# A change to a kernel

A Trainium2 kernel in Tile for eight cores. Each change is traced through the code before it is run; then its result is given, and at the end why.

## The inputs

From the reference program:

~~~python
D_MODEL = 1024
BATCH = 1
SEQ = 256
DEPTH = 2
HEAD_DIM = 64
A_HEADS = 4
A_WIDTH = A_HEADS * HEAD_DIM
B_WIDTH = 256
SHORT_CONV = 3
C_WIDTH = 256
CONF_CONV = 31
D_Q_HEADS = 8
D_KV_HEADS = 2
D_GROUP = D_Q_HEADS // D_KV_HEADS
D_WIDTH = D_Q_HEADS * HEAD_DIM
D_KV_WIDTH = D_KV_HEADS * HEAD_DIM
WINDOW = 128
Q_BLOCK = 128
N_BRANCH = 4
REL_BUCKETS = 32
REL_MAX_DIST = 128
PLE_DIM = 256
D_FF = 2816
EPS = 1e-6
NEG_INF = -1e30
A_QKV_END = 3 * A_WIDTH
A_F_END = A_QKV_END + A_HEADS
B_END = A_F_END + 3 * B_WIDTH
C_END = B_END + 2 * C_WIDTH
D_END = C_END + D_WIDTH + 2 * D_KV_WIDTH
N_IN = D_END + N_BRANCH * D_MODEL
kernel_name = 'hybrid_gated_parallel_mixer'
_drawn_inputs = setup_float32
def setup_float32(seed: int = 0) -> dict:
    key = jax.random.key(0)
    ks = iter(jax.random.split(key, 48))
    def nrm(shape, scale):
        return scale * jax.random.normal(next(ks), shape, jnp.float32)
    def gain(shape):
        return 1.0 + nrm(shape, 0.05)
    D, F = D_MODEL, D_FF
    return {
        'x': nrm((BATCH, SEQ, D), 1.0),
        'p': nrm((DEPTH, BATCH, SEQ, PLE_DIM), 1.0),
        'ffn1_norm_pre': gain((DEPTH, D)),
        'ffn1_w_gu': nrm((DEPTH, D, 2 * F), D ** -0.5),
        'ffn1_w_down': nrm((DEPTH, F, D), F ** -0.5),
        'ffn1_norm_post': gain((DEPTH, D)),
        'mix_norm_pre': gain((DEPTH, D)),
        'w_in': nrm((DEPTH, D, N_IN), D ** -0.5),
        'b_forget': 3.0 + nrm((DEPTH, A_HEADS), 1.0),
        'b_gate': nrm((DEPTH, N_BRANCH * D), 0.1),
        'conv_short': nrm((DEPTH, SHORT_CONV, B_WIDTH), SHORT_CONV ** -0.5),
        'conv_dw': nrm((DEPTH, CONF_CONV, C_WIDTH), CONF_CONV ** -0.5),
        'conv_dw_bias': nrm((DEPTH, C_WIDTH), 0.02),
        'conv_ln_gain': gain((DEPTH, C_WIDTH)),
        'conv_ln_bias': nrm((DEPTH, C_WIDTH), 0.02),
        'attn_sinks': nrm((DEPTH, D_Q_HEADS), 0.5),
        'rel_bias': nrm((REL_BUCKETS, D_Q_HEADS), 0.5),
        'w_br_a': nrm((DEPTH, A_WIDTH, D), A_WIDTH ** -0.5),
        'w_br_b': nrm((DEPTH, B_WIDTH, D), B_WIDTH ** -0.5),
        'w_br_c': nrm((DEPTH, C_WIDTH, D), C_WIDTH ** -0.5),
        'w_br_d': nrm((DEPTH, D_WIDTH, D), D_WIDTH ** -0.5),
        'w_o': nrm((DEPTH, D, D), D ** -0.5),
        'mix_norm_post': gain((DEPTH, D)),
        'ffn2_norm_pre': gain((DEPTH, D)),
        'ffn2_w_gu': nrm((DEPTH, D, 2 * F), D ** -0.5),
        'ffn2_w_down': nrm((DEPTH, F, D), F ** -0.5),
        'ffn2_norm_post': gain((DEPTH, D)),
        'ple_norm_gate': gain((DEPTH, D)),
        'w_ple_gate': nrm((DEPTH, D, D), D ** -0.5),
        'w_ple': nrm((DEPTH, PLE_DIM, D), PLE_DIM ** -0.5),
        'ple_norm_post': gain((DEPTH, D)),
    }
def setup_float32(seed=0):
    import zlib
    import numpy as np
    out = dict(_drawn_inputs(seed))
    spreads = {}
    factors = {'conv_dw_bias': 2.863, 'conv_ln_bias': 6.015, 'attn_sinks': 8.0, 'ple_norm_gate': 6.13}
    for name, (base, spread) in spreads.items():
        noise = np.random.default_rng([zlib.crc32(name.encode()), seed]).standard_normal(out[name].shape)
        drawn = base * np.exp(spread * noise) if base else spread * noise
        out[name] = __import__('jax').numpy.asarray(drawn.astype(out[name].dtype))
    for name, factor in factors.items():
        out[name] = (out[name] * factor).astype(out[name].dtype)
    return out
def setup_inputs():
    return {k: jnp.asarray(v).astype(jnp.bfloat16) for k, v in setup_float32(0).items()}
~~~

## The kernel

This version passes the check below.

~~~python
import math
import numpy as np
import ml_dtypes
import concourse.bass as bass
from concourse import mybir
BF = mybir.dt.bfloat16
F32 = mybir.dt.float32
I32 = mybir.dt.int32
ALU = mybir.AluOpType
AF = mybir.ActivationFunctionType
AX = mybir.AxisListType
ALL = ("core_a", "core_b", "hbm")
D = 1024
FL = 352
A_F = 768
B0 = 772
C0 = B0 + 768
D0 = C0 + 512
G0 = D0 + 768
EPS = 1e-6
NEG = -1e30
MAGIC = 0x5F3759DF
QK1, QK2, T3, T4, GT, VF = 0, 128, 256, 384, 416, 928
WIN_N = 928 + 97
def input_shard_spec():
    return {
        "ffn1_w_down": (None, ALL, None),
        "ffn2_w_down": (None, ALL, None),
        "w_o": (None, ALL, None),
        "w_br_a": (None, None, ALL),
        "w_br_b": (None, None, ALL),
        "w_br_c": (None, None, ALL),
        "w_br_d": (None, None, ALL),
        "attn_sinks": (None, ALL),
        "rel_bias": (None, ALL),
        "conv_short": (None, None, ALL),
        "conv_dw": (None, None, ALL),
        "conv_dw_bias": (None, ALL),
    }
def _consts():
    ident = np.eye(128, dtype=np.float32)
    j = np.arange(128)[:, None]
    kk = np.arange(256)[None, :]
    tri = (j <= kk).astype(np.float32)
    q = np.arange(128)[:, None]
    k = np.arange(128)[None, :]
    mask = np.where(k <= q, 0.0, NEG).astype(np.float32)
    dm = np.tile(np.eye(32, dtype=np.float32), (4, 1))
    oh = np.zeros((128, 384), dtype=np.float32)
    for i in range(383):
        dist = 255 - i
        if 0 <= dist < 128:
            if dist < 16:
                b = dist
            else:
                val = np.float32(np.log(np.float32(dist) / np.float32(16.0))) / np.float32(math.log(128 / 16)) * np.float32(16)
                b = min(16 + int(val), 31)
            oh[b, i] = 1.0
        else:
            oh[32, i] = NEG
    oh[32, 383] = NEG
    return np.concatenate([ident, tri, mask, dm, oh], axis=1).astype(ml_dtypes.bfloat16)
def kernel(tc, ins, outs):
    nc = tc.nc
    V, S, P, T, SP = nc.vector, nc.scalar, nc.gpsimd, nc.tensor, nc.sync
    GROUPS = [list(range(8))]
    out = outs[0]
    from contextlib import ExitStack
    ctx = ExitStack()
    cst = ctx.enter_context(tc.tile_pool(name="cst", bufs=1))
    wp = ctx.enter_context(tc.tile_pool(name="wp", bufs=1))
    ap2 = ctx.enter_context(tc.tile_pool(name="act", bufs=1))
    hp = ctx.enter_context(tc.tile_pool(name="hp", bufs=2))
    sm = ctx.enter_context(tc.tile_pool(name="sm", bufs=4))
    pb = ctx.enter_context(tc.tile_pool(name="pb", bufs=6, space=bass.MemoryType.PSUM))
    pq = ctx.enter_context(tc.tile_pool(name="pq", bufs=2, space=bass.MemoryType.PSUM))
    dr = ctx.enter_context(tc.tile_pool(name="dr", bufs=1, space=bass.MemoryType.DRAM))
    def bank():
        return pb.tile([128, 512], F32, name="bank")
    def small():
        return pq.tile([128, 512], F32, name="sbank")
    pid = SP.partition_id()
    S.preload_act_table_set("natural_log_exp_and_others")
    xs = cst.tile([32, 1024], BF, name="xs")
    for h in range(2):
        SP.dma_start(out=xs[16 * h:16 * h + 16, :], in_=ins["x"][0, bass.ds(pid * 16 + 128 * h, 16), :])
    tab = nc.inline_tensor(_consts(), name="ktab")
    cid = cst.tile([128, 128], BF, name="cid")
    S.dma_start(out=cid[:], in_=tab[:, 0:128])
    grow0 = cst.tile([16, 128], BF, name="grow0")
    S.dma_start(out=grow0[:], in_=ins["ffn1_norm_pre"].rearrange("l (c p) -> (l c) p", p=128))
    ident = cid[:]
    cn = cst.tile([128, 928], BF, name="cn")
    tri, cmask = cn[:, 128:384], cn[:, 384:512]
    dmask, onehot = cn[:, 512:544], cn[:, 544:928]
    wgu, wdn, win, wbr, wo, wpg, wpl = {}, {}, {}, {}, {}, {}, {}
    bulk = []
    def ld(out, in_):
        d = SP.dma_start(out=out, in_=in_)
        if len(bulk) >= 6:
            tc.add_manual_dep(d.ins, bulk[-2].ins.name,
                              mybir.DependencyInfo(mybir.DependencyClass.Sync, mybir.DependencyReason.DATA),
                              reason="pace the weight stream")
        bulk.append(d)
    def load_gu(f, L):
        t = wp.tile([128, 8, 768], BF, name=f"wgu{f}{L}", tag="wgu", bufs=3)
        P.memset(t[:, :, 352:384], 0.0)
        P.memset(t[:, :, 736:768], 0.0)
        src = ins[f"ffn{f}_w_gu"][L].rearrange("(k p) n -> p k n", p=128)
        for o, c in ((0, 0), (384, 2816)):
            for q in range(2):
                ld(t[:, 4 * q:4 * q + 4, o:o + 352], src[:, 4 * q:4 * q + 4, bass.ds(pid * FL + c, FL)])
        wgu[f, L] = t
    def load_dn(f, L):
        t = wp.tile([128, 3, 1024], BF, name=f"wdn{f}{L}", tag="wdn", bufs=3)
        P.memset(t[96:128, 2, :], 0.0)
        src = ins[f"ffn{f}_w_down"][L]
        ld(t[:, 0:2, :], src[0:256, :].rearrange("(k p) n -> p k n", p=128))
        ld(t[0:96, 2, :], src[256:352, :])
        wdn[f, L] = t
    def load_win(L):
        t = wp.tile([128, 8, WIN_N], BF, name=f"win{L}", tag="win")
        src = ins["w_in"][L].rearrange("(k p) n -> p k n", p=128)
        def lw(dst, n, off):
            ld(t[:, :, dst:dst + n], src[:, :, bass.ds(off, n)])
        lw(T3, 32, pid * 32 + C0)
        lw(T3 + 32, 32, pid * 32 + (C0 + 256))
        lw(T3 + 64, 32, pid * 32 + (B0 + 256))
        lw(T3 + 96, 32, pid * 32 + (B0 + 512))
        lw(QK1, 64, pid * 64 + D0)
        lw(QK1 + 64, 64, (pid // 2) * 64)
        lw(QK2, 64, (pid // 4) * 64 + (D0 + 512))
        lw(QK2 + 64, 64, (pid // 2) * 64 + 256)
        lw(VF, 64, (pid // 4) * 64 + (D0 + 640))
        lw(VF + 64, 32, pid * 32 + 512)
        lw(VF + 96, 1, (pid // 2) + A_F)
        lw(T4, 32, pid * 32 + B0)
        for b in range(4):
            for q in range(2):
                ld(t[:, 4 * q:4 * q + 4, GT + 128 * b:GT + 128 * b + 128],
                   src[:, 4 * q:4 * q + 4, bass.ds(pid * 128 + (G0 + 1024 * b), 128)])
        win[L] = t
    def load_mix(L):
        t = wp.tile([128, 10, 128], BF, name=f"wbr{L}")
        ld(t[:, 0:4, :], ins["w_br_d"][L].rearrange("(q b) n -> q b n", b=4))
        ld(t[:, 4:6, :], ins["w_br_a"][L].rearrange("(q b) n -> q b n", b=2))
        ld(t[:, 6:8, :], ins["w_br_b"][L].rearrange("(q b) n -> q b n", b=2))
        ld(t[:, 8:10, :], ins["w_br_c"][L].rearrange("(q b) n -> q b n", b=2))
        wbr[L] = t
        t = wp.tile([128, 1024], BF, name=f"wo{L}")
        ld(t[:], ins["w_o"][L])
        wo[L] = t
    def load_pg(L):
        t = wp.tile([128, 8, 1024], BF, name=f"wpg{L}")
        src = ins["w_ple_gate"][L].rearrange("(k p) n -> p k n", p=128)
        for q in range(8):
            ld(t[:, q:q + 1, :], src[:, q:q + 1, :])
        wpg[L] = t
    def load_pl(L):
        t = wp.tile([128, 2, 1024], BF, name=f"wpl{L}")
        src = ins["w_ple"][L].rearrange("(k p) n -> p k n", p=128)
        for q in range(2):
            ld(t[:, q:q + 1, :], src[:, q:q + 1, :])
        wpl[L] = t
    load_gu(1, 0)
    load_dn(1, 0)
    PD = P
    PD.dma_start(out=cn[:, 128:928], in_=tab[:, 128:928])
    grow = cst.tile([128, 128], BF, name="grow")
    gnames = ["ffn1_norm_pre", "ffn1_norm_post", "mix_norm_pre", "mix_norm_post",
              "ffn2_norm_pre", "ffn2_norm_post", "ple_norm_gate", "ple_norm_post"]
    for i, nme in enumerate(gnames):
        PD.dma_start(out=grow[16 * i:16 * i + 16, :], in_=ins[nme].rearrange("l (c p) -> (l c) p", p=128))
    srow = cst.tile([32, 128], BF, name="srow")
    V.memset(srow[:], 0.0)
    for L in range(2):
        SP.dma_start(out=srow[4 * L:4 * L + 4, :],
                     in_=ins["b_gate"][L, :].rearrange("(b n) -> b n", b=4)[:, bass.ds(pid * 128, 128)])
        PD.dma_start(out=srow[8 + 8 * L:8 + 8 * L + 7, :].rearrange("g (j c) -> g j c", j=4),
                     in_=ins["conv_dw"][L, 0:28, :].rearrange("(g j) c -> g j c", j=4))
        PD.dma_start(out=srow[8 + 8 * L + 7:8 + 8 * L + 8, 0:96].rearrange("g (j c) -> g j c", j=3),
                     in_=ins["conv_dw"][L, 28:31, :].rearrange("(g j) c -> g j c", j=3))
        PD.dma_start(out=srow[24 + L:25 + L, 0:96].rearrange("g (j c) -> g j c", j=3),
                     in_=ins["conv_short"][L:L + 1, :, :])
    PD.dma_start(out=srow[26:28, 0:32], in_=ins["conv_dw_bias"][:, :])
    lng = cst.tile([128, 2, 2, 2], BF, name="lng")
    PD.dma_start(out=lng[:, 0], in_=ins["conv_ln_gain"].rearrange("l (q b) -> q l b", b=2))
    PD.dma_start(out=lng[:, 1], in_=ins["conv_ln_bias"].rearrange("l (q b) -> q l b", b=2))
    r4 = cst.tile([1, 4], BF, name="r4")
    PD.dma_start(out=r4[:, 0:2], in_=ins["attn_sinks"].rearrange("l o -> o l"))
    SP.dma_start(out=r4[:, 2:4], in_=ins["b_forget"].rearrange("l h -> h l")[bass.ds(pid // 2, 1), :])
    rel = cst.tile([33, 1], BF, name="rel")
    PD.dma_start(out=rel[0:32, :], in_=ins["rel_bias"][:, :])
    ps_ = cst.tile([32, 2, 256], BF, name="ps_")
    for L in range(2):
        for h in range(2):
            SP.dma_start(out=ps_[16 * h:16 * h + 16, L, :], in_=ins["p"][L, 0, bass.ds(pid * 16 + 128 * h, 16), :])
    load_win(0)
    load_mix(0)
    load_gu(2, 0)
    load_dn(2, 0)
    load_pl(0)
    load_pg(0)
    load_gu(1, 1)
    load_dn(1, 1)
    load_win(1)
    load_mix(1)
    load_gu(2, 1)
    load_dn(2, 1)
    load_pl(1)
    load_pg(1)
    ones = cst.tile([128, 128], BF, name="ones")
    V.memset(ones[:], 1.0)
    onesD = cst.tile([128, 128], BF, name="onesD")
    V.memset(onesD[:], 1.0 / 256)
    V.memset(rel[32:33, :], 1.0)
    gt = cst.tile([128, 8, 2, 8], F32, name="gt")
    g0 = cst.tile([128, 16], F32, name="g0")
    pt0 = small()
    T.matmul(pt0[:, 0:16], lhsT=grow0[:], rhs=cid[0:16, 0:16], start=True, stop=True)
    V.tensor_copy(g0[:], pt0[:, 0:16])
    def gain(i, L):
        if i == 0:
            return g0[:, 8 * L:8 * L + 8].unsqueeze(2).broadcast_to([128, 8, 16])
        return gt[:, i, L, :].unsqueeze(2).broadcast_to([128, 8, 16])
    epsb = cst.tile([128, 1], F32, name="epsb")
    V.memset(epsb[:], EPS)
    def rstd(sq, n=16):
        s = small()
        for c in range(8):
            T.matmul(s[:, 0:n], lhsT=ones[:], rhs=sq[:, c, :], start=(c == 0), stop=(c == 7))
        l = sm.tile([128, n], F32, name=f"rs_l{n}")
        S.activation(l[:], s[:, 0:n], AF.Ln, scale=1.0 / D, bias=epsb[:])
        r = sm.tile([128, n], F32, name=f"rs_r{n}")
        S.activation(r[:], l[:], AF.Exp, scale=-0.5)
        return r
    def sigmoid(dst, e, l):
        S.activation(l, e, AF.Ln, bias=1.0)
        S.activation(dst, l, AF.Exp, scale=-1.0)
    def bc(r, n=16):
        return r[:].unsqueeze(1).broadcast_to([128, 8, n])
    def ag(h, dst, src, pattern="R p f -> S p R f", sizes=None, stream=None):
        with tc.collective(replica_groups=GROUPS, shared_outs=[dst], sems=1, stream=stream or f"h{h}") as cc:
            (recv,) = cc.sems
            inc = cc.remote_dma_broadcast_einops(dst, src, remote_sem=recv, repeat=pattern, sizes=sizes)
            cc.wait_inc(recv, inc, acquire=[dst])
    def a2a(h, dst, src):
        with tc.collective(replica_groups=GROUPS, shared_outs=[dst], sems=1, stream=f"h{h}") as cc:
            (recv,) = cc.sems
            inc = cc.remote_dma_broadcast_einops(dst, src, remote_sem=recv, rearrange="R p S f -> S p R f")
            cc.wait_inc(recv, inc, acquire=[dst])
    hs = [None, None]
    def pre_norm(h, gi, L):
        hv = hs[h]
        sq = ap2.tile([128, 8, 16], BF, name=f"sq{h}")
        S.activation(sq[:], hv[:], AF.Square)
        hg = ap2.tile([128, 8, 16], F32, name=f"hg{h}")
        V.tensor_tensor(hg[:], hv[:], gain(gi, L), ALU.mult)
        r = rstd(sq)
        u = ap2.tile([128, 8, 16], BF, name=f"u{h}")
        V.tensor_tensor(u[:], hg[:], bc(r), ALU.mult)
        return u
    def gather_u(h, u):
        U = ap2.tile([128, 8, 8, 16], BF, name=f"U{h}", tag=f"U{h}")
        ag(h, U[:].rearrange("p r c t -> p r (c t)"), u[:].rearrange("p c t -> p (c t)"))
        return U
    def reduce_post(h, src, gi, L):
        rv = ap2.tile([128, 8, 128], BF, name=f"rv{h}", tag=f"rv{h}")
        a2a(h, rv[:], src[:].rearrange("p s c t -> p s (c t)"))
        f = small()
        for r in range(8):
            T.matmul(f[:, 0:128], lhsT=ident, rhs=rv[:, r, :], start=(r == 0), stop=(r == 7))
        fv = f[:, 0:128].rearrange("p (c t) -> p c t", c=8)
        sq = ap2.tile([128, 8, 16], BF, name=f"sq{h}")
        S.activation(sq[:], fv, AF.Square)
        fg = ap2.tile([128, 8, 16], F32, name=f"hg{h}")
        V.tensor_tensor(fg[:], fv, gain(gi, L), ALU.mult)
        r = rstd(sq)
        t = ap2.tile([128, 8, 16], F32, name=f"pt{h}")
        V.tensor_tensor(t[:], fg[:], bc(r), ALU.mult)
        hn = hp.tile([128, 8, 16], F32, name=f"h{h}")
        V.tensor_tensor(hn[:], hs[h][:], t[:], ALU.add)
        hs[h] = hn
    def evac_parts(h, banks):
        sA = ap2.tile([128, 8, 8, 16], BF, name=f"sA{h}", tag=f"sA{h}")
        for i, b in enumerate(banks):
            src = b[:].rearrange("p (c s t) -> p s c t", c=4, s=8)
            dst = sA[:, :, 4 * i:4 * i + 4, :]
            if i == 0:
                S.copy(dst, src)
            else:
                V.tensor_copy(dst, src)
        return sA
    def ffn(h, U, f, L):
        wg, wd = wgu[f, L], wdn[f, L]
        gb, ub = bank(), bank()
        for m in range(3):
            for k in range(8):
                T.matmul(gb[:, 128 * m:128 * m + 128], lhsT=wg[:, k, 128 * m:128 * m + 128], rhs=U[:, :, k, :],
                         start=(k == 0), stop=(k == 7))
        e = ap2.tile([128, 384], F32, name=f"th{h}", tag=f"th{h}")
        S.activation(e[:], gb[:, 0:384], AF.Exp, scale=-1.0)
        t1 = ap2.tile([128, 384], F32, name=f"t1{h}", tag=f"t1{h}")
        sigmoid(e[:], e[:], t1[:])
        V.tensor_tensor(t1[:], e[:], gb[:, 0:384], ALU.mult)
        for m in range(3):
            for k in range(8):
                T.matmul(ub[:, 128 * m:128 * m + 128], lhsT=wg[:, k, 384 + 128 * m:512 + 128 * m], rhs=U[:, :, k, :],
                         start=(k == 0), stop=(k == 7))
        hid = ap2.tile([128, 3, 128], BF, name=f"hid{h}")
        V.tensor_tensor(hid[:].rearrange("p m t -> p (m t)"), t1[:], ub[:, 0:384], ALU.mult)
        banks = [bank(), bank()]
        for m in range(8):
            dst = banks[m // 4][:, 128 * (m % 4):128 * (m % 4) + 128]
            for k in range(3):
                T.matmul(dst, lhsT=wd[:, k, 128 * m:128 * m + 128], rhs=hid[:, k, :], start=(k == 0), stop=(k == 2))
        return evac_parts(h, banks)
    xp = small()
    for c in range(8):
        T.matmul(xp[:, 32 * c:32 * c + 32], lhsT=xs[:, 128 * c:128 * c + 128], rhs=cid[0:32, 0:32], start=True, stop=True)
    for h in range(2):
        t = hp.tile([128, 8, 16], F32, name=f"h{h}")
        V.tensor_copy(t[:], xp[:, 0:256].rearrange("p (c x) -> p c x", c=8)[:, :, 16 * h:16 * h + 16])
        hs[h] = t
    Us = []
    for h in range(2):
        Us.append(gather_u(h, pre_norm(h, 0, 0)))
    pt = small()
    T.matmul(pt[:, 0:128], lhsT=grow[:], rhs=ident, start=True, stop=True)
    gv = gt[:].rearrange("p n l c -> p n (l c)")
    ptv = pt[:, 0:128].rearrange("p (n m) -> p n m", n=8)
    V.tensor_copy(gv, ptv)
    V.tensor_scalar(gv[:, 1:2], ptv[:, 1:2], 0.5, None, ALU.mult)
    V.tensor_scalar(gv[:, 5:6], ptv[:, 5:6], 0.5, None, ALU.mult)
    st = cst.tile([128, 32], F32, name="st")
    pt = small()
    T.matmul(pt[:, 0:32], lhsT=srow[:], rhs=cid[0:32, 0:32], start=True, stop=True)
    V.tensor_copy(st[:], pt[:, 0:32])
    V.tensor_scalar(st[:, 0:8], pt[:, 0:8], -1.0, None, ALU.mult)
    cdw, csh = [], []
    for L in range(2):
        t = cst.tile([128, 8, 32], BF, name=f"cdw{L}")
        for g in range(8):
            V.tensor_scalar(t[:, g, :], dmask, st[:, 8 + 8 * L + g:9 + 8 * L + g], None, ALU.mult)
        cdw.append(t)
        t = cst.tile([96, 32], BF, name=f"csh{L}")
        V.tensor_scalar(t[:], cn[0:96, 512:544], st[0:96, 24 + L:25 + L], None, ALU.mult)
        csh.append(t)
    lnn = cst.tile([128, 2, 2, 2], F32, name="lnn")
    V.tensor_scalar(lnn[:], lng[:], -1.0, None, ALU.mult)
    lnp = cst.tile([128, 2, 2, 2], F32, name="lnp")
    V.tensor_copy(lnp[:], lng[:])
    sc4 = cst.tile([128, 4], F32, name="sc4")
    pt = small()
    T.matmul(pt[:, 0:4], lhsT=ones[0:1, :], rhs=r4[:], start=True, stop=True)
    V.tensor_copy(sc4[:], pt[:, 0:4])
    relb = cst.tile([33, 128], BF, name="relb")
    V.tensor_copy(relb[:], rel[:].broadcast_to([33, 128]))
    pt = small()
    T.matmul(pt[:, 0:384], lhsT=relb[:], rhs=cn[0:33, 544:928], start=True, stop=True)
    tz = cst.tile([128, 384], BF, name="tz")
    V.tensor_copy(tz[:], pt[:, 0:384])
    scr = dr.tile([128 * 384], BF, name="scr")
    SP.dma_start(out=scr[:].rearrange("(q i) -> q i", i=384), in_=tz[:])
    bm = []
    toe = scr[0:127 * 383 + 383].rearrange("(q i) -> q i", i=383) if False else None
    base = cst.tile([128, 256], BF, name="bmb")
    SP.dma_start(out=base[:], in_=scr[127:127 + 128 * 383].rearrange("(q i) -> q i", i=383)[:, 0:256])
    for L in range(2):
        t = cst.tile([128, 257], BF, name=f"bm{L}")
        V.tensor_copy(t[:, 0:256], base[:])
        V.tensor_copy(t[:, 256:257], sc4[:, L:L + 1])
        bm.append(t)
    pT = cst.tile([128, 2, 2, 32], BF, name="pT")
    pt = small()
    for L in range(2):
        for k in range(2):
            o = 32 * (2 * L + k)
            T.matmul(pt[:, o:o + 32], lhsT=ps_[:, L, 128 * k:128 * k + 128], rhs=cid[0:32, 0:32], start=True, stop=True)
    V.tensor_copy(pT[:].rearrange("p l k t -> p (l k t)"), pt[:, 0:128])
    pn = []
    def ple_proj(L):
        b = bank()
        for m in range(8):
            for k in range(2):
                T.matmul(b[:, 32 * m:32 * m + 32], lhsT=wpl[L][:, k, 128 * m:128 * m + 128], rhs=pT[:, L, k, :],
                         start=(k == 0), stop=(k == 1))
        bv = b[:, 0:256].rearrange("p (c t) -> p c t", c=8)
        sq = ap2.tile([128, 8, 32], BF, name="sqp")
        S.activation(sq[:], bv, AF.Square)
        pg = ap2.tile([128, 8, 32], F32, name="pgp")
        V.tensor_tensor(pg[:], bv, gt[:, 7, L, :].unsqueeze(2).broadcast_to([128, 8, 32]), ALU.mult)
        r = rstd(sq, 32)
        t = cst.tile([128, 8, 32], F32, name=f"pn{L}")
        V.tensor_tensor(t[:], pg[:], bc(r, 32), ALU.mult)
        pn.append(t)
    upad = []
    for h in range(2):
        t = cst.tile([128, 8, 32], BF, name=f"upad{h}")
        P.memset(t[:], 0.0)
        upad.append(t)
    x4s, x3s = [], []
    for L in range(2):
        t = cst.tile([128, 288], BF, name=f"x4{L}")
        P.memset(t[:], 0.0)
        x4s.append(t)
        t = cst.tile([96, 264], BF, name=f"x3{L}")
        P.memset(t[:], 0.0)
        x3s.append(t)
    def mixer_in(h, U, L, st8):
        w = win[L]
        x4, x3 = x4s[L], x3s[L]
        qb, gb, vb = bank(), bank(), bank()
        for (o, c0, m, pofs) in ((0, QK1, 128, 0), (128, QK2, 128, 0), (256, T3, 128, 0), (384, T4, 32, 96)):
            for k in range(8):
                T.matmul(qb[pofs:pofs + m, o:o + 128], lhsT=w[:, k, c0:c0 + m], rhs=U[:, :, k, :],
                         start=(k == 0), stop=(k == 7))
        uc = ap2.tile([128, 8, 128], BF, name=f"uc{h}", tag=f"rv{h}")
        V.tensor_copy(uc[:].rearrange("p c (r t) -> p c r t", r=8), U[:].rearrange("p r c t -> p c r t"))
        for k in range(8):
            T.matmul(vb[:, 0:97], lhsT=uc[:, k, :], rhs=w[:, k, VF:VF + 97], start=(k == 0), stop=(k == 7))
        eb = ap2.tile([32, 2, 128], F32, name=f"eb{h}")
        S.activation(eb[:, 0, :], qb[32:64, 256:384], AF.Exp, scale=-1.0)
        sigmoid(eb[:, 0, :], eb[:, 0, :], eb[:, 1, :])
        for j in range(4):
            c = 128 * h - j + 30
            V.tensor_tensor(x4[32 * j:32 * j + 32, c:c + 128], eb[:, 0, :], qb[0:32, 256:384], ALU.mult)
        cb = small()
        for g in range(8):
            T.matmul(cb[0:32, 0:128], lhsT=cdw[L][:, g, :], rhs=x4[:, 128 * h + 4 * g:128 * h + 4 * g + 128],
                     start=(g == 0), stop=(g == 7))
        yc = ap2.tile([32, 128], BF, name=f"yc{h}")
        V.tensor_scalar(yc[:], cb[0:32, 0:128], st[0:32, 26 + L:27 + L], None, ALU.add)
        Yc = ap2.tile([128, 2, 128], BF, name=f"Yc{h}")
        ag(h, Yc[:], yc[:], "R (p b) t -> S (R p) b t", dict(b=2))
        cgs = ap2.tile([32, 128], F32, name=f"cgs{h}")
        S.copy(cgs[:], qb[64:96, 256:384])
        for j in range(3):
            c = 128 * h - j + 2
            V.tensor_tensor(x3[32 * j:32 * j + 32, c:c + 128], cgs[:], qb[96:128, 256:384], ALU.mult)
        qT = ap2.tile([128, 128], BF, name=f"qT{h}")
        S.activation(qT[:], qb[:, 0:128], AF.Copy, scale=0.125)
        kT = ap2.tile([128, 128], BF, name=f"kT{h}")
        S.copy(kT[:], qb[:, 128:256])
        vt = ap2.tile([128, 96], BF, name=f"vt{h}")
        V.tensor_copy(vt[:], vb[:, 0:96])
        bgs = ap2.tile([128, 128], F32, name=f"bgs{h}")
        S.copy(bgs[96:128, :], qb[96:128, 384:512])
        yT = ap2.tile([128, 128], BF, name=f"yT{h}")
        b3 = small()
        T.matmul(b3[96:128, 0:128], lhsT=csh[L][:], rhs=x3[:, 128 * h:128 * h + 128], start=True, stop=True)
        V.tensor_tensor(yT[96:128, :], b3[96:128, 0:128], bgs[96:128, :], ALU.mult)
        nz = sm.tile([128, 1], F32, name="lf_z")
        V.tensor_scalar(nz[:], vb[:, 96:97], sc4[:, 2 + L:3 + L], -1.0, ALU.add, ALU.mult)
        zm = sm.tile([128, 1], F32, name="lf_m")
        V.scalar_tensor_tensor(zm[:], nz[:], -1.0, nz[:], ALU.mult, ALU.min)
        e = sm.tile([128, 1], F32, name="lf_e")
        S.activation(e[:], zm[:], AF.Exp)
        y = sm.tile([128, 1], F32, name="lf_y")
        S.activation(y[:], e[:], AF.Ln, bias=1.0)
        nlf = sm.tile([128, 1], F32, name="lf_n")
        V.scalar_tensor_tensor(nlf[:], nz[:], 0.0, y[:], ALU.max, ALU.add)
        lh = ap2.tile([128, 2, 128], BF, name=f"lh{h}")
        V.tensor_scalar(lh[:, 0, :], ones[:], nlf[:], None, ALU.mult)
        V.scalar_tensor_tensor(lh[:, 1, :], ones[:], nlf[:], lh[:, 0, :], ALU.mult, ALU.subtract)
        st8["kT", h], st8["vt", h], st8["lh", h] = kT, vt, lh
        for m in range(4):
            for k in range(8):
                T.matmul(gb[:, 128 * m:128 * m + 128], lhsT=w[:, k, GT + 128 * m:GT + 128 * m + 128], rhs=U[:, :, k, :],
                         start=(k == 0), stop=(k == 7))
        gth = ap2.tile([128, 4, 128], BF, name=f"gth{h}")
        ge = ap2.tile([128, 2, 512], F32, name="ge")
        nk = 128 * (h + 1)
        sd, sa = bank(), bank()
        T.matmul(sd[:, 0:nk + 1], lhsT=ident, rhs=bm[L][:, 256 - nk:257], start=True, stop=False)
        for j in range(h + 1):
            T.matmul(sd[:, 128 * j:128 * j + 128], lhsT=qT[0:64, :], rhs=st8["kT", j][0:64, :], start=False, stop=(j == h))
        for j in range(h + 1):
            for hl in range(2):
                T.matmul(sa[:, 128 * j:nk], lhsT=st8["lh", j][:, hl, :], rhs=tri[:, 0:nk - 128 * j],
                         start=(j == 0 and hl == 0), stop=False)
        T.matmul(sa[:, nk - 128:nk], lhsT=ident, rhs=cmask, start=False, stop=False)
        for j in range(h + 1):
            T.matmul(sa[:, 128 * j:128 * j + 128], lhsT=qT[64:128, :], rhs=st8["kT", j][64:128, :], start=False, stop=(j == h))
        yb = small()
        for (br, s, n) in (("d", sd, nk + 1), ("a", sa, nk)):
            mx = sm.tile([128, 1], F32, name="mx")
            V.tensor_reduce(mx[:], s[:, 0:n], AX.X, ALU.max, negate=True)
            pr = ap2.tile([128, 257], BF, name=f"pr{br}")
            ssum = sm.tile([128, 1], F32, name="ssum")
            S.activation(pr[:, 0:n], s[:, 0:n], AF.Exp, bias=mx[:], accum_out=ssum[:])
            ri = sm.tile([128, 1], F32, name="ri")
            V.reciprocal(ri[:], ssum[:])
            pn_ = ap2.tile([128, 256], BF, name=f"pn{br}")
            V.tensor_scalar(pn_[:, 0:nk], pr[:, 0:nk], ri[:], None, ALU.mult)
            pt_ = small()
            for j in range(h + 1):
                T.matmul(pt_[:, 128 * j:128 * j + 128], lhsT=pn_[:, 128 * j:128 * j + 128], rhs=ident, start=True, stop=True)
            pts = ap2.tile([128, 256], BF, name=f"pts{br}")
            if br == "d":
                S.copy(pts[:, 0:nk], pt_[:, 0:nk])
            else:
                V.tensor_copy(pts[:, 0:nk], pt_[:, 0:nk])
            p0, m, vo = (0, 64, 0) if br == "d" else (64, 32, 64)
            yb = small()
            for j in range(h + 1):
                T.matmul(yb[p0:p0 + m, 0:128], lhsT=st8["vt", j][:, vo:vo + m], rhs=pts[:, 128 * j:128 * j + 128],
                         start=(j == 0), stop=(j == h))
            V.tensor_copy(yT[p0:p0 + m, :], yb[p0:p0 + m, 0:128])
        Yd = ap2.tile([128, 8, 128], BF, name=f"Yd{h}")
        with tc.collective(replica_groups=GROUPS, shared_outs=[Yd[:]], sems=1, stream=f"h{h}") as cc:
            (recv,) = cc.sems
            inc = cc.remote_dma_broadcast_einops(Yd[:, 6:8, :], yT[96:128, :], remote_sem=recv,
                                                 repeat="R (p b) t -> S (R p) b t", sizes=dict(b=2))
            inc += cc.remote_dma_broadcast_einops(Yd[:, 0:4, :], yT[0:64, :], remote_sem=recv,
                                                  repeat="R (p b) t -> S (R p) b t", sizes=dict(b=4))
            inc += cc.remote_dma_broadcast_einops(Yd[:, 4:6, :], yT[64:96, :], remote_sem=recv,
                                                  repeat="R (p b) t -> S (R p) b t", sizes=dict(b=2))
            cc.wait_inc(recv, inc, acquire=[Yd[:]])
        for m in range(4):
            S.activation(ge[:, 0, 128 * m:128 * m + 128], gb[:, 128 * m:128 * m + 128], AF.Exp,
                         bias=st[:, 4 * L + m:4 * L + m + 1], scale=-1.0)
        sigmoid(gth[:].rearrange("p g t -> p (g t)"), ge[:, 0, :], ge[:, 1, :])
        mu = small()
        for s in range(2):
            T.matmul(mu[:, 0:128], lhsT=onesD[:], rhs=Yc[:, s, :], start=(s == 0), stop=(s == 1))
        xc = ap2.tile([128, 2, 128], F32, name=f"xc{h}")
        V.tensor_tensor(xc[:], Yc[:], mu[:, 0:128].unsqueeze(1).broadcast_to([128, 2, 128]), ALU.subtract)
        sqc = ap2.tile([128, 2, 128], BF, name=f"sqc{h}")
        S.activation(sqc[:], xc[:], AF.Square)
        vr = small()
        for s in range(2):
            T.matmul(vr[:, 0:128], lhsT=onesD[:], rhs=sqc[:, s, :], start=(s == 0), stop=(s == 1))
        rb = ap2.tile([128, 128], F32, name=f"rb{h}")
        S.activation(rb[:], vr[:, 0:128], AF.Ln, bias=epsb[:])
        S.activation(rb[:], rb[:], AF.Exp, scale=-0.5)
        V.tensor_tensor(xc[:], xc[:], rb[:].unsqueeze(1).broadcast_to([128, 2, 128]), ALU.mult)
        ec = ap2.tile([128, 2, 256], F32, name="ec")
        zc = ap2.tile([128, 2, 128], F32, name=f"zc{h}", tag=f"th{h}")
        for s in range(2):
            S.activation(ec[:, 0, 128 * s:128 * s + 128], xc[:, s, :], AF.Exp,
                         scale=lnn[:, 0, L, s:s + 1], bias=lnn[:, 1, L, s:s + 1])
            V.tensor_scalar(zc[:, s, :], xc[:, s, :], lnp[:, 0, L, s:s + 1], lnp[:, 1, L, s:s + 1], ALU.mult, ALU.add)
        sigmoid(ec[:, 0, :], ec[:, 0, :], ec[:, 1, :])
        yc2 = ap2.tile([128, 2, 128], BF, name=f"yc2{h}")
        V.tensor_tensor(yc2[:].rearrange("p s t -> p (s t)"), ec[:, 0, :], zc[:].rearrange("p s t -> p (s t)"), ALU.mult)
        return gth, Yd, yc2
    def mixer_out(h, L, gth, Yd, yc2):
        bb = bank()
        wb = wbr[L]
        for (g, lst) in ((2, [(8, yc2[:, 0, :]), (9, yc2[:, 1, :])]),
                         (0, [(4, Yd[:, 4, :]), (5, Yd[:, 5, :])]),
                         (1, [(6, Yd[:, 6, :]), (7, Yd[:, 7, :])]),
                         (3, [(i, Yd[:, i, :]) for i in range(4)])):
            for i, (wi, rhs) in enumerate(lst):
                T.matmul(bb[:, 128 * g:128 * g + 128], lhsT=wb[:, wi, :], rhs=rhs, start=(i == 0), stop=(i == len(lst) - 1))
        m4 = ap2.tile([128, 4, 128], BF, name=f"m4{h}", tag=f"t1{h}")
        V.tensor_tensor(m4[:], gth[:], bb[:].rearrange("p (g t) -> p g t", g=4), ALU.mult)
        m2 = ap2.tile([128, 2, 128], BF, name=f"m2{h}")
        V.tensor_tensor(m2[:], m4[:, 0:2, :], m4[:, 2:4, :], ALU.add)
        m1 = ap2.tile([128, 128], BF, name=f"m1{h}")
        V.tensor_tensor(m1[:], m2[:, 0, :], m2[:, 1, :], ALU.add)
        banks = [bank(), bank()]
        for m in range(8):
            T.matmul(banks[m // 4][:, 128 * (m % 4):128 * (m % 4) + 128], lhsT=wo[L][:, 128 * m:128 * m + 128], rhs=m1[:],
                     start=True, stop=True)
        return evac_parts(h, banks)
    def ple(h, L):
        u = pre_norm(h, 6, L)
        up = upad[h]
        V.tensor_copy(up[:, :, 0:16], u[:])
        b = bank()
        for j in range(4):
            for k in range(8):
                T.matmul(b[32 * j:32 * j + 32, 0:256], lhsT=up[:, k, :], rhs=wpg[L][:, k, 256 * j:256 * j + 256],
                         start=(k == 0), stop=(k == 7), tile_position=(0, 32 * j))
        tg = ap2.tile([128, 256], BF, name=f"tg{h}")
        pe = ap2.tile([128, 2, 256], F32, name=f"pe{h}")
        S.activation(pe[:, 0, :], b[:, 0:256], AF.Exp, scale=-1.0)
        sigmoid(tg[:], pe[:, 0, :], pe[:, 1, :])
        tb = small()
        for e in range(2):
            T.matmul(tb[:, 128 * e:128 * e + 128], lhsT=tg[:, 128 * e:128 * e + 128], rhs=ident, start=True, stop=True)
        t = ap2.tile([128, 8, 16], F32, name=f"pt{h}")
        tv = tb[:, 0:256].rearrange("p (e j t) -> p e j t", e=2, j=4)
        for e in range(2):
            V.tensor_tensor(t[:].rearrange("p (j e) t -> p e j t", e=2)[:, e], tv[:, e, :, 0:16],
                                   pn[L][:, :, 16 * h:16 * h + 16].rearrange("p (j e) t -> p e j t", e=2)[:, e], ALU.mult)
        hn = hp.tile([128, 8, 16], F32, name=f"h{h}")
        V.tensor_tensor(hn[:], hs[h][:], t[:], ALU.add)
        hs[h] = hn
    for L in range(2):
        st8 = {}
        for h in range(2):
            if L > 0:
                Us[h] = gather_u(h, pre_norm(h, 0, L))
        for h in range(2):
            sA = ffn(h, Us[h], 1, L)
            reduce_post(h, sA, 1, L)
            Us[h] = gather_u(h, pre_norm(h, 2, L))
        for h in range(2):
            got = mixer_in(h, Us[h], L, st8)
            sA = mixer_out(h, L, *got)
            reduce_post(h, sA, 3, L)
            Us[h] = gather_u(h, pre_norm(h, 4, L))
        ple_proj(L)
        for h in range(2):
            sA = ffn(h, Us[h], 2, L)
            reduce_post(h, sA, 5, L)
            ple(h, L)
    for h in range(2):
        hb = ap2.tile([128, 8, 16], BF, name=f"hb{h}")
        V.tensor_copy(hb[:], hs[h][:])
        ob = [bank(), bank()]
        for c in range(8):
            T.matmul(ob[c // 4][0:16, 128 * (c % 4):128 * (c % 4) + 128], lhsT=hb[:, c, :], rhs=ident, start=True, stop=True)
        ot = ap2.tile([16, 1024], BF, name=f"ot{h}", tag=f"sA{h}")
        S.copy(ot[:, 0:512], ob[0][0:16, :])
        V.tensor_copy(ot[:, 512:1024], ob[1][0:16, :])
        O = ap2.tile([128, 1024], BF, name=f"O{h}", tag=f"U{h}")
        ag(h, O[:], ot[:], "R t f -> S (R t) f")
        SP.dma_start(out=out[0, 128 * h:128 * h + 128, :], in_=O[:])
    ctx.close()
~~~

## The check

Each version is built for the chip and then run in the instruction-level simulator with its race detector on. The run must end, and the outputs must be finite and agree with the reference within bounds. A version can fail by a data race, a semaphore race, a deadlock, NaN or inf, wrong values, a read of memory that it has not written, or a refusal by the build. The simulator fills memory that was never written with NaN and refuses most reads of bytes that still belong to an earlier tile. Tile gives a tile its slot at its first write; tiles of one tag take their slots in the order in which the code first writes them, while other ready work may be reordered; a deadlock over slots is found when the kernel is built.

## Change 1, to the kernel above

~~~diff
--- before.py
+++ after.py
@@ -79,6 +79,8 @@
         return pb.tile([128, 512], F32, name="bank")
     def small():
         return pq.tile([128, 512], F32, name="sbank")
+    blk = tc.block(name="net", schedule_with_timeline_sim=True)
+    blk.__enter__()
     pid = SP.partition_id()
     S.preload_act_table_set("natural_log_exp_and_others")
     xs = cst.tile([32, 1024], BF, name="xs")
@@ -620,4 +622,5 @@
         O = ap2.tile([128, 1024], BF, name=f"O{h}", tag=f"U{h}")
         ag(h, O[:], ot[:], "R t f -> S (R t) f")
         SP.dma_start(out=out[0, 128 * h:128 * h + 128, :], in_=O[:])
+    blk.__exit__(None, None, None)
     ctx.close()
~~~

### Trace

1. Hunk 1, after `def small()`: adds `blk = tc.block(name="net", schedule_with_timeline_sim=True)` and `blk.__enter__()`. Hunk 2, after the final store loop: adds `blk.__exit__(None, None, None)` before `ctx.close()`. No tile, shape, tag, `bufs`, index, collective or operand is edited. The candidate effect is instruction order inside the block.

2. Nesting. The eight pools are entered through `ctx` before `blk`, and `blk` exits before `ctx.close()`. The block therefore closes inside the pools. `pid`, the act table preload and every tile are created inside it and used inside it, so no tile crosses out. How the builder implements this block is left out and is not guessed at.

3. Is any accumulation broken by a new TensorE order? In `ffn`, `gb` holds three groups in one bank: m=0 at columns 0:128, m=1 at 128:256, m=2 at 256:384. Weights come in halves, k 0..3 and k 4..7. If m=1, k=0 (`start=(k == 0)`) were moved in front of m=0, k=4 while the second half was in flight, the clear would cover the whole bank on those quadrants. The Trainium skill's PSUM page says m=0 would then overwrite its partial sum. Test: Tile tracks overlap by bank, and two TensorE instructions on one bank keep queue order. m=0, k=7 therefore stays ahead of m=1, k=0. The same order covers `qb`, the middle group m=4 in the output banks, and the last one m=7. Closed by bank-level dependencies, provided the block keeps them.

4. `sd` in the mixer, h=1: nk=256. The bias matmul writes 0:257 with start=True, then j=0 writes 0:128 and j=1 writes 128:256, both start=False. Their order is held by overlap with the bias write. `sa` starts with j=0, hl=0 over 0:256, and later matmuls overlap it.

5. Can `small()` deadlock, with two slots? First writes of tag `sbank` keep code order. The outer `yb = small()` in the mixer is never written, so it takes no slot. In the branch loop, `pt_` takes one and the inner `yb` another; `pt_` is read by `pts` before `yb` is written. For general reordering, take the earliest unissued instruction in code order. Its slot can be held only by earlier tiles of the same tag, whose accessors all precede it, or code order itself would be infeasible. So it can proceed.

6. Same question for `bank`, six slots. Mixer h=0 writes qb, vb, gb, sd, sa, then bb: six. The two output banks need two releases. `qb` is last read by the `bgs` copy and `vb` by `nz`, both in front of those writes in code. The argument of step 5 holds again, last trip included (`ob` needs two).

7. Single-slot SBUF tags. `U0` is rewritten by the next gather or by `O`; its readers are earlier in code. `uc` shares `rv0` with the receive buffer; `uc` is read by the eight `vb` matmuls before `a2a` fills `rv0`. Remote writers on other cores are the hard case: `shared_outs=[dst]` declares the buffer to the collective, and `acquire=[dst]` orders local readers behind arrival. Nothing there rests on code distance.

8. Semaphores. Each collective has `sems=1` on stream `h0` or `h1`. All cores build one program, with only `pid` dynamic, so a moved collective moves alike on every core. The mixer's three broadcasts sum `inc` on one `recv` and wait once for the total; they may finish in any order.

9. Ordinary DMAs. `scr` is written from `tz` and read back into `base` at offset 127. The skill's DMA page says queues give no order here, so a semaphore is required; Tile tracks the DRAM tile's write and read. The paced stream adds a dependency from load n to load n-2, always backward, so these edges alone form no cycle.

10. Unwritten reads: `x4`, `x3` and `upad` are memset whole and then partly rewritten. The memsets overlap the matmul reads and vector writes, so they stay first. `srow` is memset before its partial DMAs, overlapping them. `x4s[L]` is shared by both h: h=0 reads columns up to 0+28+127=155, and h=1 writes from 128-3+30=155. That overlap is tracked as a write after a read, so order stays.

11. Weighing: no data dependency is removed and each reordering tried is closed by a tracked dependency. The riskiest new freedom is another group's `start` in a shared bank, closed by step 3. The residual risk is the scheduler mode itself, whose lines are absent, with the build or a hang as the likely place. The forecast is a pass.

Verdict before the run: it passes the check (chance of passing: 66 in 100).

### Result

The version passed the check.

## Why change 1 passed

A near version deadlocked:

~~~text
concourse.bass_interp.DeadlockException: Deadlock detected!
Tile wgu21_263 (needed by I-264, InstMemset from kernel.py::107) is waiting for a slot of tag 'wgu' of pool 'wp' (bufs=3); all of that tag's slots are held by wgu10_128, wgu11_224, wgu20_201.
Tile wdn21_270 (needed by I-271, InstMemset from kernel.py::116) is waiting for a slot of tag 'wdn' of pool 'wp' (bufs=3); all of that tag's slots are held by wdn10_135, wdn11_231, wdn20_208.
Tile win1_235 (needed by I-236, InstDMACopy from kernel.py::99) is waiting for a slot of tag 'win' of pool 'wp' (bufs=1); all of that tag's slots are held by win0_173.
[cut]
~~~

From that version to this one:

~~~diff
--- before.py
+++ after.py
@@ -80,4 +80,6 @@
     def small():
         return pq.tile([128, 512], F32, name="sbank")
+    blk = tc.block(name="net", schedule_with_timeline_sim=True)
+    blk.__enter__()
     pid = SP.partition_id()
     S.preload_act_table_set("natural_log_exp_and_others")
@@ -590,6 +592,4 @@
         V.tensor_tensor(hn[:], hs[h][:], t[:], ALU.add)
         hs[h] = hn
-    blk = tc.block(name="net", schedule_with_timeline_sim=True)
-    blk.__enter__()
     for L in range(2):
         st8 = {}
~~~

The rule, drawn from the code and the near version's message: where a block holds both the matmuls that free a ring slot and the readers of the weight load that waits for it, that load must lie in the same scheduling scope.

Every weight load is written before the last `for L in range(2)`, the loop that calls `ffn` and `mixer_in`. Tag `wgu` has `bufs=3` and four tiles in order: `wgu10`, `wgu20`, `wgu11`, `wgu21`. The first write of `wgu21` is the `P.memset` in `load_gu(2, 1)`. It needs the slot of `wgu10`, whose readers are the `ffn` matmuls inside the loop. `wdn` has the same shape, and `win1` must wait for `win0`, because `win` has one slot. Strict code order is therefore infeasible. The kernel works only because later reads may be scheduled before the waiting loads.

The near version opened the block just before the loop. The loads stood outside and the reads inside. The printed part of its message names these three tags: `wgu21_263`, `wdn21_270` and `win1_235` wait while the earlier tiles hold every slot. Likely the work in front of the block had to be scheduled before any of its contents; the block's implementation is not printed.

Here `blk.__enter__()` precedes `pid` and all loads, and `blk.__exit__` follows the final stores. Loads and readers share one scope, so the `ffn` and `mixer_in` matmuls can run and release the slots. The kernel without any block had the same protection.

On a chip. No chip run of this version is shown, and a pass in the simulator leaves that open.

The trace in hindsight. The forecast was right, but the decisive risk was never tested. Step 2 came nearest, noting that tiles are created and used inside the block, without linking this to slot release. Steps 5 and 6 argue from code order for `sbank` and `bank`, where it holds. That argument fails for `wgu`, `wdn` and `win`, whose waiting first writes precede the readers of the tiles holding the slots. Step 7 covers single-slot tags yet omits `win`. Step 5's general claim, "So it can proceed", therefore does not follow for the whole program: strict code order is infeasible here, and the earliest unissued instruction can be a weight load that waits for a slot. The pass settles step 11's doubt about a build refusal or hang for this placement only.

To carry over. When a scheduling block is added or its start moved, list each tag with more tiles than `bufs` and check that the first writes of the tiles holding the slots, the waiting first writes and the readers that free their slots fall on the same side of the boundary.
